# A change to a kernel

A Trainium2 kernel in raw Bass. Each change is traced through the code before it is run; then its result is given, and at the end why.

## The inputs

From the reference program:

~~~python
D_MODEL = 1024
BATCH = 1
SEQ = 512
DEPTH = 2
CHUNK = 64
MEM_LEN = 256
EPS = 1e-6
SC_DIM = 512
SC_WIDTH = 3
SSM_HEADS = 16
SSM_HEAD_DIM = 64
SSM_INNER = SSM_HEADS * SSM_HEAD_DIM
SSM_GROUPS = 2
SSM_STATE = 128
SSM_CONV = 4
SSM_CONV_DIM = SSM_INNER + 2 * SSM_GROUPS * SSM_STATE
GDN_HEADS = 8
GDN_DK = 128
GDN_DV = 128
GDN_CONV = 4
GDN_QK = GDN_HEADS * GDN_DK
GDN_V = GDN_HEADS * GDN_DV
SB_HEADS = 8
SB_HEAD_DIM = 64
SB_DIM = SB_HEADS * SB_HEAD_DIM
SB_BLOCK = 128
XA_HEADS = 4
XA_HEAD_DIM = D_MODEL // XA_HEADS
MOE_GROUPS = 4
MOE_EXPERTS_PER_GROUP = 8
MOE_EXPERTS = MOE_GROUPS * MOE_EXPERTS_PER_GROUP
MOE_TOPK = 2
MOE_FF = 512
MOE_BLOCK = 128
EVEN_SPLITS = (SC_DIM, 2 * SC_DIM, 3 * SC_DIM, 3 * SC_DIM + SSM_INNER, 3 * SC_DIM + SSM_INNER + SSM_CONV_DIM)
EVEN_IN = 3 * SC_DIM + SSM_INNER + SSM_CONV_DIM + SSM_HEADS
EVEN_MIX = SC_DIM + SSM_INNER
GDN_QKV = 2 * GDN_QK + GDN_V
ODD_IN = GDN_QKV + GDN_V + 2 * GDN_HEADS + 3 * SB_DIM
~~~

The reference program's inputs, by name, type and shape:

~~~text
x: float32 [1, 512, 1024]
mem: float32 [1, 256, 1024]
mem_norm: float32 [1024]
final_norm: float32 [1024]
norm_mix: float32 [2, 1024]
norm_xa: float32 [2, 1024]
norm_ffn: float32 [2, 1024]
xa_wq: float32 [2, 1024, 1024]
xa_wk: float32 [2, 1024, 1024]
xa_wv: float32 [2, 1024, 1024]
xa_wo: float32 [2, 1024, 1024]
moe_w_group: float32 [2, 1024, 4]
moe_b_group: float32 [2, 4]
moe_w_expert: float32 [2, 1024, 32]
moe_b_expert: float32 [2, 32]
moe_w_gate: float32 [2, 32, 1024, 512]
moe_w_up: float32 [2, 32, 1024, 512]
moe_w_down: float32 [2, 32, 512, 1024]
ev_w_in: float32 [1, 1024, 4112]
ev_sc_conv: float32 [1, 3, 512]
ev_ssm_conv_w: float32 [1, 4, 1536]
ev_ssm_conv_b: float32 [1, 1536]
ev_ssm_dt_bias: float32 [1, 16]
ev_ssm_a_log: float32 [1, 16]
ev_ssm_d: float32 [1, 16]
ev_ssm_norm: float32 [1, 1024]
ev_w_out: float32 [1, 1536, 1024]
od_w_in: float32 [1, 1024, 5648]
od_gdn_conv: float32 [1, 4, 3072]
od_gdn_dt_bias: float32 [1, 8]
od_gdn_a_log: float32 [1, 8]
od_gdn_norm: float32 [1, 128]
od_w_out: float32 [1, 1536, 1024]
~~~

## The kernel

This version passes the check below. Parts that the changes do not touch are left out, as marked.

~~~python
from contextlib import ExitStack
import numpy as np
import concourse.bass as bass
from concourse import mybir
F32, I32 = mybir.dt.float32, mybir.dt.int32
ALU = mybir.AluOpType
ACT = mybir.ActivationFunctionType
AX = mybir.AxisListType
P = 128
D = 1024
KD = D // P
SEQ = 512
NT = SEQ // P
# ... lines 14 to 17 left out
SSM_H, SSM_P, SSM_G, SSM_N = 16, 64, 2, 128
SSM_INNER = SSM_H * SSM_P
XBC = SSM_INNER + 2 * SSM_G * SSM_N
GH, GDK = 8, 128
# ... lines 22 to 32 left out
def constant_columns():
    r = np.arange(P)
    a, b = r[:, None], r[None, :]
    cols = {
        "ident": a == b,
        "upper": a <= b,
# ... lines 39 to 41 left out
        "ones": np.ones((P, P)),
# ... lines 43 to 55 left out
    at, parts, where = 0, [], {}
# ... lines 57 to 72 left out
def small_columns(i):
# ... lines 74 to 82 left out
    ab0 = 4 * GH * GDK
    cols["w_ab"] = weight_tiles(i["od_w_in"][0][:, ab0:ab0 + 2 * GH])
# ... lines 85 to 96 left out
class Ring:
    def __init__(self, banks, full, free):
        self.banks, self.full, self.free = banks, full, free
        self.filled = self.emptied = 0
    def fill(self):
        n = self.filled
        self.filled += 1
        return self.banks[n % len(self.banks)], n + 1
    def empty(self):
        n = self.emptied
        self.emptied += 1
        return self.banks[n % len(self.banks)], n + 1
    def all(self):
        return self.stored(self.filled)
    def stored(self, n):
        return n + len(self.banks)
# ... lines 113 to 122 left out
        self.slots, self.full, self.free = slots, full, free
# ... lines 124 to 145 left out
        self.arena = sb("arena", 20992)
# ... lines 147 to 150 left out
        self.R = Ring(self.banks[4:], self.sem("dve_bank_full"), self.sem("dve_bank_free"))
# ... lines 152 to 164 left out
    def c(self, name):
        at, n = self.cwhere[name]
        return self.constbuf[:, at:at + n]
    def s(self, name):
        at, n = self.swhere[name]
        return self.smallbuf[:, at:at + n]
    def at(self, off, n, **dims):
        v = self.arena[:, off:off + n]
        if dims:
            names = list(dims)
            v = v.rearrange(f"p ({' '.join(names)} x) -> p {' '.join(names)} x", **dims)
        return v
# ... lines 177 to 180 left out
class Norm:
# ... lines 182 to 235 left out
    def pe(self, pe):
        k = self.k
        for i in range(self.n):
            pe.wait_ge(self.hn, self.hn0 + i + 1)
            for half in range(2):
                bank, free = k.R.fill()
# ... lines 242 to 258 left out
class CrossAttention:
# ... lines 260 to 287 left out
    def pe(self, pe):
        k = self.k
        pe.wait_ge(k.R.free, k.R.all())
        for n in range(2):
# ... lines 292 to 294 left out
            for pair in range(2):
                bank, free = k.A.fill()
# ... lines 297 to 307 left out
        for n in range(2):
# ... lines 309 to 311 left out
            for m in range(4):
                bank, free = k.A.fill()
# ... lines 314 to 321 left out
        for i in range(NT):
            for hp in range(2):
                bank, free = k.A.fill()
# ... lines 325 to 331 left out
        for n in range(2):
# ... lines 333 to 335 left out
            for j in range(NM):
                bank, free = k.A.fill()
# ... lines 338 to 347 left out
        def weighted(hh):
            pe.wait_ge(k.R.free, pt_done[hh])
            pe.wait_ge(k.A.free, v_stored)
            for c in range(2):
                bank, free = k.A.fill()
# ... lines 353 to 358 left out
        for hh in range(XH):
            for j in range(NM):
                bank, free = k.R.fill()
# ... lines 362 to 372 left out
    def act(self, act):
# ... lines 374 to 387 left out
        for i in range(NT):
            for hp in range(2):
                bank, full = k.A.empty()
                act.wait_ge(self.mx, self.mx0 + 2 * i + hp + 1)
                for s in range(2):
                    hh = 2 * hp + s
                    ins = act.activation(self.prob[:, i, hh, :], bank[:, s * MEM:(s + 1) * MEM], ACT.Exp,
# ... lines 395 to 429 left out
    def normalise(self, dve, i):
        k = self.k
        dve.wait_ge(k.A.free, k.A.stored(self.a0 + 12 + 2 * i + 2))
# ... lines 433 to 440 left out
        slot, full, free = k.W.load()
# ... lines 442 to 451 left out
        slot, full, free = own.load()
# ... lines 453 to 459 left out
def project_rows(k, pe, tiles, between=None):
    blocks = [k.W.take() for _ in range(len(tiles) // 4)]
    for _, full, got in blocks:
        pe.wait_ge(full, got)
    for i in range(NT):
        for n in range(2):
            bank, free = k.R.fill()
# ... lines 467 to 505 left out
class Moe:
    DVE_STEPS = 1
    def __init__(self, k, l):
# ... lines 509 to 512 left out
        self.S = k.at(8192, 512, i=NT)
# ... lines 514 to 522 left out
        self.tmp = 14080
# ... lines 524 to 558 left out
    def further(self, eng, body, before=None, after=None):
# ... lines 560 to 615 left out
    def gate_up(self, pe, sg, g, wait, w, alone=False, free_first=False):
# ... lines 617 to 632 left out
    def down(self, pe, sg, g, wait, w, alone=False):
# ... lines 634 to 705 left out
    def pe(self, pe):
        k, sg = self.k, self.main
        self.norm.pe(pe)
        bank, free = k.R.fill()
        pe.wait_ge(k.R.free, free)
        pe.wait_ge(k.R.free, k.R.stored(k.R.filled - 1))
# ... lines 712 to 717 left out
        bank, free = k.R.fill()
        pe.wait_ge(k.R.free, free)
        pe.wait_ge(self.routed, self.routed0 + 1)
        for i in range(NT + 1):
            for j in range(min(i + 1, NT)):
                mm = pe.matmul(bank[:, i * NE:(i + 1) * NE], k.c("supper") if j == i else k.c("ones"),
# ... lines 724 to 763 left out
    def act(self, act):
# ... lines 765 to 768 left out
        act.activation(t["gexp"], t["gdiff"], ACT.Exp).then_inc(self.rexpd, 1)
        act.wait_ge(self.rexp, self.rexp0 + 2)
        act.activation(t["eexp"], t["ediff"], ACT.Exp).then_inc(self.rexpd, 1)
# ... lines 772 to 785 left out
    def route_tiles(self):
        k, at, out = self.k, self.tmp, {}
# ... lines 788 to 831 left out
    def route(self, dve):
        k, t, link = self.k, self.route_tiles(), self.k.dlink
        logits = t["logits"]
        bank, full = k.R.empty()
# ... lines 836 to 839 left out
        dve.wait_ge(k.R.free, k.R.stored(k.R.emptied))
        groups, experts = logits[:, :, 0:NG], logits[:, :, NG:NG + NE]
        link(dve.tensor_reduce(t["gmax"], groups, AX.X, ALU.max))
        dve.tensor_tensor(t["gdiff"], groups, spread(t["gmax"], NG), ALU.subtract).then_inc(self.rexp, 1)
# ... lines 844 to 852 left out
        dve.tensor_tensor(t["ediff"], t["m2"], t["m1"], ALU.subtract).then_inc(self.rexp, 1)
# ... lines 854 to 874 left out
        dve.sem_inc(self.routed, 1)
        bank, full = k.R.empty()
# ... lines 877 to 888 left out
        dve.sem_inc(k.R.free, 1)
# ... lines 890 to 916 left out
        self.further(dve, again, after=lambda: dve.drain().then_inc(self.more_done, 1))
# ... lines 918 to 955 left out
class Even:
# ... lines 957 to 960 left out
    def __init__(self, k):
# ... lines 962 to 983 left out
        (self.dt, self.adt, self.cum, self.ecum, self.tot, self.etot, self.toend, self.dte, self.t0,
         self.t1) = [small(j) for j in range(10)]
        self.ea = k.at(9984, 16)
# ... lines 987 to 1008 left out
    def pool(self, pool):
# ... lines 1010 to 1012 left out
        pool.wait_ge(k.R.free, k.R.stored(self.chunk_r(0)))
        upper = k.c("upper").unsqueeze(1).broadcast_to([P, 4, P])
        for i in range(NT):
# ... lines 1016 to 1018 left out
            def segment(hb):
# ... lines 1020 to 1022 left out
                pool.tensor_tensor(self.G[:, n % 2, :].rearrange("p (h t) -> p h t", h=4), upper,
# ... lines 1024 to 1034 left out
        self.memory.load(pool, k.R.free, k.R.stored(self.r0 + self.R_JOBS - 8 - MemoryRows.R_JOBS))
    def chunk_r(self, i):
        return self.r0 + 8 + 8 + 10 + 2 + 3 * i + 2 * max(i - 1, 0) + 2 * min(i, NT - 1)
    def pe(self, pe):
# ... lines 1039 to 1041 left out
        pe.sem_inc(k.W.free, len(self.PLACES))
        pe.wait_ge(k.R.free, k.R.all())
        def project(ring, w, m):
            bank, free = ring.fill()
# ... lines 1046 to 1060 left out
        def turned(m):
            pe.wait_ge(self.silu, m + 1)
            bank, free = k.R.fill()
# ... lines 1064 to 1068 left out
        bank, free = k.R.fill()
# ... lines 1070 to 1076 left out
        for m in range(12):
# ... lines 1078 to 1080 left out
            if m == 1:
                bank, free = k.R.fill()
# ... lines 1083 to 1085 left out
                pe.matmul(bank[:, 0:64], k.c("upper"), adt, start=True, stop=True)
                pe.matmul(bank[:, 64:128], k.c("ones"), adt, start=True, stop=True).then_inc(k.R.full, 1)
# ... lines 1088 to 1092 left out
        def z_rows(i, n):
            bank, free = k.A.fill()
# ... lines 1095 to 1100 left out
        for i in range(NT):
            tok = slice(i * P, (i + 1) * P)
            bank, free = k.R.fill()
# ... lines 1104 to 1109 left out
            def segment(hb):
                n = 4 * i + hb
                bank, free = k.A.fill()
# ... lines 1113 to 1126 left out
            if i:
                pe.wait_ge(self.state_ready, 2 * i)
                for g in range(SSM_G):
                    bank, free = k.R.fill()
# ... lines 1131 to 1135 left out
            bank, free = k.R.fill()
# ... lines 1137 to 1143 left out
            bank, free = k.R.fill()
# ... lines 1145 to 1148 left out
            if i < NT - 1:
                for g in range(SSM_G):
                    bank, free = k.R.fill()
# ... lines 1152 to 1155 left out
        for i in range(NT):
            pe.wait_ge(self.normed, i + 1)
            for half in range(2):
                bank, free = k.R.fill()
# ... lines 1160 to 1169 left out
    def act(self, act):
        k = self.k
        self.norm.act(act)
        for m in range(4):
            bank, full = k.A.empty()
            act.wait_ge(k.A.full, full)
            if m >= 2:
                act.wait_ge(k.R.free, k.R.stored(self.r0 + 8 + 2 * (m - 2) + 1))
# ... lines 1178 to 1185 left out
        act.activation(self.ea, k.s("a_log"), ACT.Exp).then_inc(self.dte_out, 1)
# ... lines 1187 to 1189 left out
        for m in range(12):
            if m == 3:
                act.wait_ge(self.cexp, 1)
                act.activation(self.ecum, self.cum, ACT.Exp).then_inc(self.dte_out, 1)
                act.activation(self.etot, self.tot, ACT.Exp).then_inc(self.dte_out, 1)
                act.wait_ge(self.cexp, 2)
                act.activation(self.toend, self.t1, ACT.Exp).then_inc(self.dte_out, 1)
# ... lines 1197 to 1210 left out
        def gate(i):
            act.wait_ge(k.A.free, k.A.stored(k.A.emptied))
            act.activation(self.z(i), self.z(i), ACT.Silu).then_inc(self.z_ready, 1)
        for i in range(NT):
# ... lines 1215 to 1217 left out
            for hb in range(4):
                bank, full = k.A.empty()
                act.wait_ge(k.A.full, full)
                act.activation(self.E[:, hb % 2, :], bank, ACT.Exp).then_inc(k.A.free, 1)
# ... lines 1222 to 1235 left out
    def dve(self, dve):
        k = self.k
        link = k.dlink
# ... lines 1239 to 1243 left out
        for m in range(4):
# ... lines 1245 to 1247 left out
            dve.wait_ge(k.A.free, k.A.stored(self.a0 + m + 1))
            dve.tensor_tensor(self.pad3[:, b, 2:2 + SEQ], self.cg[:, b, :], bank, ALU.mult).then_inc(k.R.free, 1)
            dve.wait_ge(k.R.free, k.R.stored(k.R.emptied))
# ... lines 1251 to 1263 left out
        bank, full = k.R.empty()
# ... lines 1265 to 1268 left out
        dve.wait_ge(k.R.free, k.R.stored(k.R.emptied))
        dve.sem_inc(self.dte_in, 1)
        dve.wait_ge(self.dte_out, 4)
        link(dve.scalar_tensor_tensor(self.dt, self.dt, 0.0, self.t0, ALU.max, ALU.add))
        ea = self.ea.unsqueeze(1).broadcast_to([P, NT, SSM_H])
        dve.scalar_tensor_tensor(self.adt, self.dt, -1.0, ea, ALU.mult, ALU.mult).then_inc(self.dt_first, 1)
        for m in range(12):
            dve.wait_ge(k.A.free, k.A.stored(self.a0 + 4 + m + 1))
# ... lines 1277 to 1283 left out
            if m == 1:
                bank, full = k.R.empty()
                dve.wait_ge(k.R.full, full)
                link(dve.tensor_copy(self.cum, bank[:, 0:64].rearrange("p (i h) -> p i h", i=NT)))
                dve.tensor_copy(self.tot, bank[:, 64:128].rearrange("p (i h) -> p i h", i=NT)).then_inc(k.R.free, 1)
                dve.wait_ge(k.R.free, k.R.stored(k.R.emptied))
                link(dve.tensor_tensor(self.t1, self.tot, self.cum, ALU.subtract))
                dve.sem_inc(self.cexp, 2)
# ... lines 1292 to 1296 left out
        upper = k.c("upper").unsqueeze(1).broadcast_to([P, SSM_G, P])
# ... lines 1298 to 1300 left out
        for i in range(NT):
# ... lines 1302 to 1306 left out
            dve.tensor_tensor(self.cb, bank[:, 0:256].rearrange("p (g t) -> p g t", g=2), upper,
                              ALU.mult).then_inc(k.R.free, 1)
            dve.wait_ge(k.R.free, k.R.stored(k.R.emptied))
            def weigh(hb):
                n = 4 * i + hb
                dve.wait_ge(k.A.free, k.A.stored(self.segment_turn(n) + 1))
# ... lines 1313 to 1317 left out
            if i:
# ... lines 1319 to 1324 left out
                dve.wait_ge(k.R.free, k.R.stored(k.R.emptied))
# ... lines 1326 to 1335 left out
            if i < NT - 1:
                for g in range(SSM_G):
                    st = self.state[:, g, :]
                    if i:
                        s3 = st.rearrange("p (h d) -> p h d", h=8)
                        link(dve.tensor_tensor(s3, s3, spread(self.etot[:, i, 8 * g:8 * g + 8], SSM_P), ALU.mult))
# ... lines 1342 to 1347 left out
                dve.wait_ge(k.R.free, k.R.stored(k.R.emptied))
                dve.sem_inc(self.state_ready, 2)
        dve.wait_ge(k.R.free, k.R.stored(k.R.emptied))
# ... lines 1351 to 1367 left out
def softplus_tail(act, x, src, done, base):
    act.activation(x, src, ACT.Abs).then_inc(done, 1)
    act.wait_ge(done, base + 1)
    act.activation(x, x, ACT.Exp, scale=-1.0).then_inc(done, 1)
# ... lines 1372 to 1374 left out
    return m.unsqueeze(1).broadcast_to([P, n, m.shape[1]])
def in_order(setup, level, scan):
    for part in range(4):
        setup(0, part)
    for c in range(NT):
        for l in range(1, LEVELS):
            level(c, l, 0)
            if c and l == 1:
                scan(c - 1, 0)
            level(c, l, 1)
            if c and l < 3:
                scan(c - 1, l)
            if c < NT - 1 and l > 2:
                setup(c + 1, l - 3)
    for part in range(3):
        scan(NT - 1, part)
def half_turns():
    a = [("column", t) for t in range(12)] + [("turned back", t) for t in range(8)]
    r = [("turned", t) for t in range(12)]
    def setup(c, part):
        if part == 0:
            a.extend([("decay", c), ("growth", c)])
        elif part == 1:
            r.extend([("kk", c), ("qk", c)])
        elif part == 2:
            a.extend([("L'", c), ("qk'", c)])
        else:
            a.append(("T0'", c))
    def level(c, l, step):
        for two in range(2):
            if step == 0:
                a.append(("LT", c, l, two))
            else:
                r.extend([("T", c, l, two), ("T'", c, l, two)] if l < LEVELS - 1 else [("T'", c, l, two)])
    def scan(c, part):
        if part == 0 and c:
            r.append(("kS", c))
        elif part == 1:
            a.append(("new", c))
        elif part == 2:
            r.extend([("o", c), ("S", c)] if c < NT - 1 else [("o", c)])
    in_order(setup, level, scan)
    a.extend(("gate", i) for i in range(NT))
    r.extend(("gated", i) for i in range(NT))
    return a, r
class Odd:
    A_TURNS, R_TURNS = half_turns()
    A_HALF, R_HALF = len(A_TURNS), len(R_TURNS)
    W_BLOCKS = 0
    PLACES = (1, 3, 4, 5, 2)
    A_JOBS = 2 * A_HALF + 12 + 8 * 5
    R_JOBS = 8 + 2 + 2 * R_HALF + 32 + 8 + MemoryRows.R_JOBS
    def __init__(self, k):
        self.k = k
        self.uT = k.at(0, 4096, k=KD)
        self.mixT = k.at(4096, 6144, k=MIXT)
        self.norm = Norm(k, lambda i: k.h[:, i, :], NT, k.s("g_mix1"), self.uT)
        self.memory = MemoryRows(k)
        self.qT = k.at(10240, 2048, h=4)
        self.kT = k.at(12288, 2048, h=4)
        self.ktok = k.at(14336, 2048, i=NT)
        self.vtok = k.at(16384, 2048, i=NT)
        self.qtok = k.at(6144, 2048, i=NT)
        self.xpad = k.at(18432, 2 * 516, b=2)
        self.acc = k.at(19464, 1024, b=2)
        self.sil = k.at(8192, 1024, b=2)
        self.sqr = k.at(9216, 1024, b=2)
        self.b = [k.at(8192 + 512 * j, 512, h=4) for j in range(4)] + [k.at(18432 + 512 * j, 512, h=4) for j in range(4)]
        self.state = k.at(20480, 512, h=4)
        per = lambda j: k.decays[:, 32 * j:32 * j + 32].rearrange("p (i h) -> p i h", i=NT)
        self.g, self.beta, self.egl, self.etot = per(0), per(1), per(2), per(3)
        tmp = lambda j: k.at(8192 + 32 * j, 32, i=NT)
        self.araw, self.braw, self.t0, self.cum, self.ebeta, self.den = [tmp(j) for j in range(6)]
        self.ea = k.at(8192 + 32 * 6, GH)
        self.sq = k.at(10240, 2048, m=4)
        self.sk = k.at(12288, 2048, m=4)
        self.sv = k.at(14336, 2048, i=NT)
        s = lambda n: k.sem(f"gdn_{n}")
        self.pads, self.conv, self.silu = s("pads"), s("convolved"), s("silu")
        self.gin, self.gout, self.gready, self.cin = s("gates_in"), s("gates_out"), s("decays_ready"), s("cum_in")
        self.squares, self.ssum, self.means, self.roots, self.recip, self.scaled = (
            s("squares"), s("square_sums"), s("means"), s("roots"), s("reciprocals"), s("scaled"))
        self.seg, self.edec, self.dmask, self.tinit, self.lmask, self.kd, self.rhs, self.done = (
            s("segments_in"), s("decayed_qk"), s("decay_masked"), s("inverse_begun"), s("level_masked"), s("k_decayed"),
            s("rhs_ready"), s("chunk_done"))
        self.gatedz = s("gated")
        t = lambda n: k.sem(f"stick_{n}")
        self.sa, self.se, self.ssp, self.sw, self.swm = (
            t("sizes"), t("softplus"), t("softplus_masked"), t("weights"), t("weights_masked"))
    def loads(self):
        w = self.k.dram["od_w_in"][0]
        cols = []
        for hf in range(2):
            cols += [512 * hf, 1024 + 512 * hf, 2048 + 512 * hf, 3072 + 512 * hf]
        base = 4 * GH * GDK + 2 * GH
        cols += [base, base + 512, base + 1024]
        for c in cols:
            yield w[:, c:c + 512].rearrange("(k p) n -> p k n", p=P)
        for j in range(3):
            yield self.k.dram["od_w_out"][0][j * 512:(j + 1) * 512, :].rearrange("(k p) n -> p k n", p=P)
    def sp(self, sp):
        load_own_ring(self.k, sp, "odd", self.w0, self.PLACES, self.loads(),
                      (self.k.A.free, self.k.A.stored(self.a0 + self.A_JOBS)))
    def A(self, hf, *key):
        return self.a0 + hf * self.A_HALF + self.A_TURNS.index(key)
    def R(self, hf, *key):
        return self.r0 + 10 + hf * self.R_HALF + self.R_TURNS.index(key)
    def stored_a(self, hf, *key):
        return self.k.A.stored(self.A(hf, *key) + 1)
    def stored_r(self, hf, *key):
        return self.k.R.stored(self.R(hf, *key) + 1)
    def buffers(self, c):
        if c % 2 == 0:
            return self.b
        slot = self.k.W6.slots[self.w0 % WSLOTS].rearrange("p (j h t) -> p j h t", j=8, h=4)
        return [slot[:, j, :, :] for j in range(8)]
    def stick_buffers(self):
        k = self.k
        slot = k.W6.slots[self.w0 % WSLOTS]
        return [k.at(16384, 1280), slot[:, 0:1280]], [k.at(17664, 1280), k.at(18944, 1280), slot[:, 1280:2560]]
    def pe(self, pe):
        k = self.k
        self.norm.pe(pe)
        k.W = own_ring(k, "odd", self.w0, self.PLACES)
        pe.sem_inc(k.W.free, len(self.PLACES))
        pe.wait_ge(k.R.free, k.R.all())
        bank, free = k.R.fill()
        pe.wait_ge(k.R.free, free)
        wab = k.s("w_ab").rearrange("p (k n) -> p k n", k=KD)
        for i in range(NT):
            for c in range(KD):
# ... lines 1506 to 1517 stand in the diff
            self.pe_gate(pe, hf)
        self.pe_stick(pe)
        project_rows(k, pe, [self.mixT[:, c, :] for c in range(MIXT)], self.memory.norm.pe)
        pe.drain().then_inc(k.W.free, k.W.owed)
        k.W = k.W6
    def block(self, pe):
        w, full, got = self.k.W.take()
        pe.wait_ge(full, got)
        return w.rearrange("p (k n) -> p k n", k=KD)
    def columns(self, pe, w, m):
        k = self.k
        bank, free = k.A.fill()
        pe.wait_ge(k.A.free, free)
        for c in range(KD):
            mm = pe.matmul(bank, w[:, c, m * P:(m + 1) * P], self.uT[:, c, :], start=c == 0, stop=c == KD - 1)
            k.W.first(mm)
        mm.then_inc(k.A.full, 1)
    def rows(self, pe, w, i):
        k = self.k
        bank, free = k.A.fill()
        pe.wait_ge(k.A.free, free)
        for c in range(KD):
            mm = pe.matmul(bank, self.uT[:, c, i * P:(i + 1) * P], w[:, c, :], start=c == 0, stop=c == KD - 1)
            k.W.first(mm)
        mm.then_inc(k.A.full, 1)
    def four(self, pe, ring, f, turn=None, heads=range(4)):
        assert turn is None or turn == ring.filled
        bank, free = ring.fill()
        pe.wait_ge(ring.free, free)
        for h in heads:
            mm = f(bank[:, h * P:(h + 1) * P], h)
        mm.then_inc(ring.full, 1)
    def pe_project(self, pe, hf):
        k = self.k
        def turned(t):
            pe.wait_ge(self.silu, 12 * hf + t + 1)
            self.four(pe, k.R, lambda out, i: pe.transpose(out, self.sil[:, t % 2, i * P:(i + 1) * P], k.c("ident")))
        for t in range(12):
# ... lines 1556 to 1561 stand in the diff
                turned(t - 2)
        turned(10)
        turned(11)
        for kind, x in enumerate((self.qtok, self.ktok)):
            pe.wait_ge(self.scaled, 8 * hf + 4 * kind + 4)
            for h in range(4):
                self.four(pe, k.A, lambda out, i: pe.transpose(out, x[:, i, h * P:(h + 1) * P], k.c("ident")))
    def pe_setup(self, pe, hf, c, part):
        k, n, b = self.k, 4 * hf + c, self.buffers(c)
        tok = slice(c * P, (c + 1) * P)
        if part == 0:
            for key, lhs, rhs in (("decay", "upper", b[1]), ("growth", "ones", b[0])):
                assert k.A.filled == self.A(hf, key, c)
                bank, free = k.A.fill()
                pe.wait_ge(k.A.free, free)
                pe.wait_ge(self.seg, 2 * n + 2)
                pe.matmul(bank, k.c(lhs), rhs.rearrange("p h t -> p (h t)"), start=True, stop=True).then_inc(k.A.full, 1)
        elif part == 1:
            if c == 0:
                pe.wait_ge(k.A.free, self.stored_a(hf, "turned back", 7))
            self.four(pe, k.R, lambda out, h: pe.matmul(out, self.kT[:, h, tok], self.kT[:, h, tok], start=True,
                                                        stop=True), self.R(hf, "kk", c))
            self.four(pe, k.R, lambda out, h: pe.matmul(out, self.qT[:, h, tok], self.kT[:, h, tok], start=True,
                                                        stop=True), self.R(hf, "qk", c))
        elif part == 2:
            pe.wait_ge(k.R.free, self.stored_r(hf, "qk", c))
            self.four(pe, k.A, lambda out, h: pe.transpose(out, b[0][:, h, :], k.c("ident")), self.A(hf, "L'", c))
            self.four(pe, k.A, lambda out, h: pe.transpose(out, b[2][:, h, :], k.c("ident")), self.A(hf, "qk'", c))
        else:
            pe.wait_ge(self.tinit, n + 1)
            self.four(pe, k.A, lambda out, h: pe.transpose(out, b[6][:, h, :], k.c("ident")), self.A(hf, "T0'", c))
    def pe_level(self, pe, hf, c, l, step):
        k, n, b = self.k, 4 * hf + c, self.buffers(c)
        product = lambda x, y: lambda out, h: pe.matmul(out, x[:, h, :], y[:, h, :], start=True, stop=True)
        for two in range(2):
            heads = range(2 * two, 2 * two + 2)
            if step == 0:
                pe.wait_ge(self.lmask, 6 * n + l)
                if l > 1:
                    pe.wait_ge(k.R.free, self.stored_r(hf, "T", c, l - 1, two))
                self.four(pe, k.A, product(b[2], b[6]), self.A(hf, "LT", c, l, two), heads)
                continue
            if l > 1:
                pe.wait_ge(k.R.free, self.stored_r(hf, "T'", c, l - 1, two))
            pe.wait_ge(k.A.free, self.stored_a(hf, "LT", c, l, two))
            if l < LEVELS - 1:
                self.four(pe, k.R, product(b[7], b[0]), self.R(hf, "T", c, l, two), heads)
            self.four(pe, k.R, product(b[0], b[7]), self.R(hf, "T'", c, l, two), heads)
    def pe_scan(self, pe, hf, c, part):
        k, n, b, state = self.k, 4 * hf + c, self.buffers(c), self.state
        if part == 0:
            if c:
                pe.wait_ge(self.edec, 2 * n + 2)
                pe.wait_ge(self.done, n)
                self.four(pe, k.R, lambda out, h: pe.matmul(out, b[5][:, h, :], state[:, h, :], start=True, stop=True),
                          self.R(hf, "kS", c))
        elif part == 1:
            pe.wait_ge(k.R.free, self.stored_r(hf, "T'", c, LEVELS - 1, 1))
            pe.wait_ge(self.rhs, n + 1)
            self.four(pe, k.A, lambda out, h: pe.matmul(out, b[7][:, h, :], b[6][:, h, :], start=True, stop=True),
                      self.A(hf, "new", c))
        else:
            pe.wait_ge(k.A.free, self.stored_a(hf, "new", c))
            def out_rows(out, h):
                if c:
                    pe.matmul(out, b[4][:, h, :], state[:, h, :], start=True, stop=False)
                return pe.matmul(out, b[3][:, h, :], b[0][:, h, :], start=c == 0, stop=True)
            self.four(pe, k.R, out_rows, self.R(hf, "o", c))
# ... lines 1630 to 1633 left out
    def pe_gate(self, pe, hf):
# ... lines 1635 to 1639 left out
        for i in range(NT):
            pe.wait_ge(self.gatedz, 4 * hf + i + 1)
            bank, free = k.R.fill()
            pe.wait_ge(k.R.free, free)
            for j in range(4):
                mm = pe.transpose(bank[:, j * P:(j + 1) * P], self.vtok[:, i, j * P:(j + 1) * P], k.c("ident"))
                k.W.first(mm)
            mm.then_inc(k.R.full, 1)
    def width(self, kt):
        return SEQ - kt * P
    def span(self, x, kt):
        at = sum(self.width(j) for j in range(kt))
        return x[:, at:at + self.width(kt)]
    def pe_stick(self, pe):
        k = self.k
        pe.wait_ge(k.R.free, k.R.all())
        for _ in range(2):
            w = self.block(pe)
            for m in range(4):
                self.columns(pe, w, m)
            k.W.owed += 1
        w = self.block(pe)
        for i in range(NT):
            self.rows(pe, w, i)
        k.W.owed += 1
        pe.wait_ge(k.A.free, k.A.all())
        sps, lgs = self.stick_buffers()
        def logits(hh):
            m, at = hh // 2, SBD * (hh % 2)
            for kt in reversed(range(NT)):
                bank, free = k.A.fill()
                pe.wait_ge(k.A.free, free)
                pe.matmul(bank[:, 0:self.width(kt)], self.sk[at:at + SBD, m, kt * P:(kt + 1) * P],
                          self.sq[at:at + SBD, m, kt * P:SEQ], start=True, stop=True).then_inc(k.A.full, 1)
        def between(hh):
            for j, kt in enumerate(reversed(range(NT))):
                pe.wait_ge(self.ssp, 4 * hh + j + 1)
                bank, free = k.R.fill()
                pe.wait_ge(k.R.free, free)
                for later in range(kt, NT):
                    mm = pe.matmul(bank[:, (later - kt) * P:self.width(kt)],
                                   k.c("lower") if later == kt else k.c("ones"), self.span(sps[hh % 2], later),
                                   start=later == kt, stop=later == NT - 1)
                mm.then_inc(k.R.full, 1)
        def values(hh):
            pe.wait_ge(self.swm, 4 * hh + 4)
            at = SBD * (hh % 2)
            bank, free = k.A.fill()
            pe.wait_ge(k.A.free, free)
            for kt in range(NT):
                mm = pe.matmul(bank[at:at + SBD, kt * P:SEQ], self.sv[:, kt, hh * SBD:(hh + 1) * SBD],
                               self.span(lgs[hh % 3], kt), start=kt == 0, stop=kt == NT - 1)
            mm.then_inc(k.A.full, 1)
        logits(0)
        for hh in range(SBH):
            if hh < SBH - 1:
                logits(hh + 1)
            between(hh)
            if hh:
                values(hh - 1)
        values(SBH - 1)
        pe.wait_ge(k.A.free, k.A.all())
        pe.wait_ge(k.R.free, k.R.all())
    def act(self, act):
        k = self.k
        self.norm.act(act)
        act.activation(self.ea, k.s("gdn_alog"), ACT.Exp).then_inc(self.gout, 1)
# ... lines 1707 to 1715 stand in the diff
                       for f in (self.act_setup, self.act_level, self.act_scan)))
            self.act_gate(act, hf)
        self.act_stick(act)
        self.memory.norm.act(act)
    def act_project(self, act, hf):
        k = self.k
        w = k.s("gdn_conv")
        act.wait_ge(self.pads, hf + 1)
        def silu(t):
            n = 12 * hf + t
            act.wait_ge(self.conv, n + 1)
            if t >= 2:
# ... lines 1728 to 1733 stand in the diff
            bank, full = k.A.empty()
            act.wait_ge(k.A.full, full)
            if t >= 2:
                act.wait_ge(self.silu, 12 * hf + t - 1)
            tile = 8 * (t // 4) + 4 * hf + t % 4
            act.activation(self.xpad[:, t % 2, 3:3 + SEQ], bank, ACT.Copy)
            act.activation(self.acc[:, t % 2, :], bank, ACT.Copy,
                           scale=w[:, 4 * tile + 3:4 * tile + 4]).then_inc(k.A.free, 1)
            if t:
                silu(t - 1)
        silu(11)
        for x in (self.qT, self.kT):
            for h in range(4):
                bank, full = k.A.empty()
                act.wait_ge(k.A.full, full)
                act.activation(x[:, h, :], bank, ACT.Copy).then_inc(k.A.free, 1)
    def act_store(self, act, dst, func=ACT.Copy):
        k = self.k
        bank, full = k.A.empty()
        act.wait_ge(k.A.full, full)
        act.activation(dst, bank.rearrange("p (h t) -> p h t", h=4), func).then_inc(k.A.free, 1)
    def act_setup(self, act, hf, c, part):
        n, b = 4 * hf + c, self.buffers(c)
        if part == 0:
            if hf or c > 1:
                act.wait_ge(self.done, max(n - 1, 4 * hf))
            self.act_store(act, b[2], ACT.Exp)
            self.act_store(act, b[3], ACT.Exp)
        elif part == 2:
            self.act_store(act, b[1])
            act.wait_ge(self.edec, 2 * n + 2)
            self.act_store(act, b[3])
        elif part == 3:
            self.act_store(act, b[7])
    def act_level(self, act, hf, c, l, step):
        if step == 0:
            for two in range(2):
                bank, full = self.k.A.empty()
                act.wait_ge(self.k.A.full, full)
                heads = slice(2 * two, 2 * two + 2)
                act.activation(self.buffers(c)[0][:, heads, :], bank.rearrange("p (h t) -> p h t", h=4)[:, heads, :],
                               ACT.Copy).then_inc(self.k.A.free, 1)
    def act_scan(self, act, hf, c, part):
        if part == 1:
            self.act_store(act, self.buffers(c)[0])
    def act_gate(self, act, hf):
        k = self.k
        act.wait_ge(self.done, 4 * hf + 4)
        for i in range(NT):
            bank, full = k.A.empty()
            act.wait_ge(k.A.full, full)
            if i >= 2:
                act.wait_ge(self.gatedz, 4 * hf + i - 1)
            act.activation(self.b[4 + i % 2], bank.rearrange("p (h t) -> p h t", h=4), ACT.Silu).then_inc(k.A.free, 1)
            if i == 1:
                act.wait_ge(self.means, 2 * hf + 2)
                act.activation(k.stat[:, 16:32], k.stat[:, 16:32], ACT.Sqrt).then_inc(self.roots, 1)
    def act_stick(self, act):
        k = self.k
        for x, scale in ((self.sq, SBD ** -0.5), (self.sk, 1.0)):
            for m in range(4):
                bank, full = k.A.empty()
                act.wait_ge(k.A.full, full)
                act.activation(x[:, m, :], bank, ACT.Copy, scale=scale).then_inc(k.A.free, 1)
        for i in range(NT):
            bank, full = k.A.empty()
            act.wait_ge(k.A.full, full)
            act.activation(self.sv[:, i, :], bank, ACT.Copy).then_inc(k.A.free, 1)
        def store_values(hh):
            at = SBD * (hh % 2)
            bank, full = k.A.empty()
            act.wait_ge(k.A.full, full)
            act.activation(self.mixT[at:at + SBD, 8 + hh // 2, :], bank[at:at + SBD, :], ACT.Copy).then_inc(k.A.free, 1)
        r0 = self.r0 + 10 + 2 * self.R_HALF
        sps, lgs = self.stick_buffers()
        def softplus(hh):
            for kt in reversed(range(NT)):
                bank, full = k.A.empty()
                act.wait_ge(k.A.full, full)
                act.activation(self.span(lgs[hh % 3], kt), bank[:, 0:self.width(kt)], ACT.Copy).then_inc(k.A.free, 1)
            for j, kt in enumerate(reversed(range(NT))):
                act.wait_ge(self.sa, 4 * hh + j + 1)
                sp = self.span(sps[hh % 2], kt)
                act.activation(sp, sp, ACT.Exp, scale=-1.0).then_inc(self.se, 1)
            for j, kt in enumerate(reversed(range(NT))):
                act.wait_ge(self.se, 8 * hh + j + 1)
                sp = self.span(sps[hh % 2], kt)
                act.activation(sp, sp, ACT.Ln, bias=1.0).then_inc(self.se, 1)
        softplus(0)
        for hh in range(SBH):
            if hh < SBH - 1:
                softplus(hh + 1)
            for j, kt in enumerate(reversed(range(NT))):
                act.wait_ge(k.R.free, k.R.stored(r0 + 4 * hh + j + 1))
                lt = self.span(lgs[hh % 3], kt)
                act.activation(lt, lt, ACT.Exp).then_inc(self.sw, 1)
            if hh:
                store_values(hh - 1)
        store_values(SBH - 1)
    def dve(self, dve):
        k, link = self.k, self.k.dlink
        self.norm.dve(dve)
        bank, full = k.R.empty()
        dve.wait_ge(k.R.full, full)
        raw = bank[:, 0:64].rearrange("p (i n) -> p i n", i=NT)
        bias = k.s("gdn_dtb").unsqueeze(1).broadcast_to([P, NT, GH])
        link(dve.tensor_tensor(self.araw, raw[:, :, 0:GH], bias, ALU.add))
        dve.tensor_copy(self.braw, raw[:, :, GH:2 * GH]).then_inc(k.R.free, 1)
        dve.wait_ge(k.R.free, k.R.stored(k.R.emptied))
        dve.sem_inc(self.gin, 1)
        dve.wait_ge(self.gout, 5)
        link(dve.scalar_tensor_tensor(self.t0, self.araw, 0.0, self.t0, ALU.max, ALU.add))
        ea = self.ea.unsqueeze(1).broadcast_to([P, NT, GH])
# ... lines 1847 to 1860 stand in the diff
                       for f in (self.dve_setup, self.dve_level, self.dve_scan)))
            self.dve_gate(dve, hf)
        self.dve_stick(dve)
        add_rows(k, dve, self.memory.norm.dve)
    def dve_project(self, dve, hf):
        k, link = self.k, self.k.dlink
        w = k.s("gdn_conv")
        dve.memset(self.xpad[:, :, 0:3], 0.0).then_inc(self.pads, 1)
        dve.wait_ge(self.pads, hf + 1)
        def store(t):
            bank, full = k.R.empty()
            dve.wait_ge(k.R.full, full)
            dst = (self.qtok, self.ktok, self.vtok)[t // 4]
            dve.tensor_copy(dst[:, :, (t % 4) * P:(t % 4 + 1) * P],
                            bank.rearrange("p (i f) -> p i f", i=NT)).then_inc(k.R.free, 1)
        for t in range(12):
            dve.wait_ge(k.A.free, self.stored_a(hf, "column", t))
            tile = 8 * (t // 4) + 4 * hf + t % 4
            for j in range(3):
                ins = dve.scalar_tensor_tensor(self.acc[:, t % 2, :], self.xpad[:, t % 2, j:j + SEQ],
                                               w[:, 4 * tile + j:4 * tile + j + 1], self.acc[:, t % 2, :], ALU.mult,
                                               ALU.add)
                if j < 2:
# ... lines 1884 to 1889 stand in the diff
                self.reduce_square(dve, 12 * hf + n, k.stat[:, 16 + 4 * n:20 + 4 * n])
            if t == 10:
                dve.wait_ge(self.ssum, 12 * hf + 8)
                dve.tensor_scalar(k.stat[:, 16:48], k.stat[:, 16:48], EPS, None, ALU.add).then_inc(self.means, 1)
                dve.wait_ge(self.roots, 2 * hf + 1)
                link(dve.reciprocal(k.stat[:, 16:48], k.stat[:, 16:48]))
                dve.tensor_scalar(k.stat[:, 16:32], k.stat[:, 16:32], GDK ** -0.5, None,
                                  ALU.mult).then_inc(self.recip, 1)
        store(10)
        store(11)
    def reduce_square(self, dve, n, dst):
        dve.wait_ge(self.squares, n + 1)
        dve.tensor_reduce(dst, self.sqr[:, n % 2, :].rearrange("p (h d) -> p h d", h=4), AX.X,
                          ALU.add).then_inc(self.ssum, 1)
    def dve_setup(self, dve, hf, c, part):
        k, n, b, link = self.k, 4 * hf + c, self.buffers(c), self.k.dlink
        tok = slice(c * P, (c + 1) * P)
        if part == 1:
            dve.wait_ge(k.A.free, self.stored_a(hf, "growth", c))
            dve.tensor_tensor(b[4], self.qT[:, :, tok], b[3], ALU.mult).then_inc(self.edec, 1)
            dve.tensor_tensor(b[5], self.kT[:, :, tok], b[3], ALU.mult).then_inc(self.edec, 1)
            bank, full = k.R.empty()
            dve.wait_ge(k.R.full, full)
            dve.wait_ge(self.dmask, 2 * n + 2)
            dve.scalar_tensor_tensor(b[0].rearrange("p h t -> p (h t)"), bank, -1.0,
                                     b[0].rearrange("p h t -> p (h t)"), ALU.mult, ALU.mult).then_inc(k.R.free, 1)
            bank, full = k.R.empty()
            dve.wait_ge(k.R.full, full)
            dve.tensor_tensor(b[2], bank.rearrange("p (h t) -> p h t", h=4), b[2], ALU.mult).then_inc(k.R.free, 1)
        elif part == 2:
            dve.wait_ge(k.R.free, self.stored_r(hf, "kk", c))
            link(dve.tensor_tensor(b[6], b[0], over_heads(k.c("below0")), ALU.mult))
            dve.tensor_tensor(b[6], b[6], over_heads(k.c("ident")), ALU.add).then_inc(self.tinit, 1)
    def dve_level(self, dve, hf, c, l, step):
        k, b = self.k, self.buffers(c)
        if step == 1:
            for two in range(2):
                heads = slice(2 * two, 2 * two + 2)
                for t in (b[6], b[7]) if l < LEVELS - 1 else (b[7],):
                    bank, full = k.R.empty()
                    dve.wait_ge(k.R.full, full)
                    dve.tensor_tensor(t[:, heads, :], t[:, heads, :],
                                      bank.rearrange("p (h t) -> p h t", h=4)[:, heads, :],
                                      ALU.add).then_inc(k.R.free, 1)
    def dve_scan(self, dve, hf, c, part):
        k, n, b, link, state = self.k, 4 * hf + c, self.buffers(c), self.k.dlink, self.state
        four = lambda bank: bank.rearrange("p (h t) -> p h t", h=4)
        heads = slice(4 * hf, 4 * hf + 4)
        if part == 0:
            v = self.vtok[:, c, :].rearrange("p (h d) -> p h d", h=4)
            dve.wait_ge(k.A.full, self.A(hf, "LT", c, LEVELS - 1, 1) + 1)
            if c:
                bank, full = k.R.empty()
                dve.wait_ge(k.R.full, full)
                dve.tensor_tensor(b[6], v, four(bank), ALU.subtract).then_inc(k.R.free, 1)
                dve.wait_ge(k.R.free, self.stored_r(hf, "kS", c))
                v = b[6]
            dve.tensor_tensor(b[6], v, spread(self.beta[:, c, heads], P), ALU.mult).then_inc(self.rhs, 1)
        elif part == 2:
            bank, full = k.R.empty()
            dve.wait_ge(k.R.full, full)
            dve.tensor_copy(self.vtok[:, c, :], bank).then_inc(k.R.free, 1)
            if c < NT - 1:
                if c:
                    link(dve.tensor_tensor(state, state, spread(self.etot[:, c, heads], P), ALU.mult))
                bank, full = k.R.empty()
                dve.wait_ge(k.R.full, full)
# ... lines 1957 to 1960 left out
            dve.wait_ge(k.R.free, k.R.stored(k.R.emptied))
            dve.sem_inc(self.done, 1)
    def dve_gate(self, dve, hf):
        k, link = self.k, self.k.dlink
# ... lines 1965 to 1976 left out
    def dve_stick(self, dve):
        k, link = self.k, self.k.dlink
# ... lines 1979 to 1981 left out
        def sizes(hh):
            for j, kt in enumerate(reversed(range(NT))):
                dve.wait_ge(k.A.free, k.A.stored(a0 + 4 * hh + max(hh - 2, 0) + j + 1))
# ... lines 1985 to 1994 left out
        for hh in range(SBH):
            if hh < SBH - 1:
                sizes(hh + 1)
            for kt in reversed(range(NT)):
# ... lines 1999 to 2001 left out
                dve.tensor_tensor(lt, lt, bank[:, 0:self.width(kt)], ALU.subtract).then_inc(k.R.free, 1)
# ... lines 2003 to 2008 left out
    def pool(self, pool):
        k = self.k
        for hf in range(2):
# ... lines 2012 to 2023 left out
            pool.wait_ge(self.gready, 1)
# ... lines 2025 to 2035 left out
        self.memory.load(pool, k.A.free, k.A.stored(self.a0 + self.A_JOBS))
# ... lines 2037 to 2040 left out
    def pool_setup(self, pool, hf, c, part):
        k, n, b = self.k, 4 * hf + c, self.buffers(c)
        heads = slice(4 * hf, 4 * hf + 4)
        if part == 0:
# ... lines 2045 to 2050 left out
            pool.tensor_tensor(b[0], over_heads(k.c("upper")), g, ALU.mult).then_inc(self.seg, 1)
# ... lines 2052 to 2066 left out
    def pool_scan(self, pool, hf, c, part):
        n, b = 4 * hf + c, self.buffers(c)
        if part == 0 and c < NT - 1:
            pool.wait_ge(self.lmask, 6 * n + 6)
            kt = self.ktok[:, c, :].rearrange("p (h d) -> p h d", h=4)
            pool.tensor_tensor(b[1], kt, spread(self.egl[:, c, slice(4 * hf, 4 * hf + 4)], P),
# ... lines 2073 to 2089 left out
def build_program(nc, dram, consts, small, which=STAGES):
    with ExitStack() as ctx:
# ... lines 2092 to 2103 left out
        dchain, achain, pchain = k.sem("dve_chain"), k.sem("act_chain"), k.sem("pool_chain")
# ... lines 2105 to 2124 left out
        def _(pe):
            pe.sem_inc(k.W.free, WSLOTS)
# ... lines 2127 to 2134 left out
        def _(act):
            k.alink = Links(act, achain)
            act.sem_inc(k.A.free, len(k.A.banks))
            act.wait_ge(ready, 48)
            for n, st in enumerate(plan):
                if n:
                    between(act, n)
                assert k.A.emptied == st.a0, (n, k.A.emptied, st.a0)
                st.act(act)
                if isinstance(st, (Even, Odd, CrossAttention)) and isinstance(plan[n + 1], (CrossAttention, Moe)):
                    end = st.r0 + st.R_JOBS
                    memory = 0 if isinstance(st, CrossAttention) else MemoryRows.R_JOBS
                    plan[n + 1].norm.early(act, lambda i: k.R.stored(end - 6 + 2 * i - (memory if i < 2 else 0)))
        @block.vector
        def _(dve):
            k.dlink = Links(dve, dchain)
            dve.sem_inc(k.R.free, len(k.R.banks))
            for name in ("pair", "more0", "more1"):
                if f"{name}_sc_added" in k.sems:
                    dve.sem_inc(k.sem(f"{name}_sc_added"), 2)
            dve.wait_ge(ready, 48)
            for n, st in enumerate(plan):
                if n:
                    between(dve, n)
                assert k.R.emptied == st.r0, (n, k.R.emptied, st.r0)
# ... lines 2160 to 2177 left out
~~~

## The check

Each version is built for the chip and then run in the instruction-level simulator with its race detector on. The run must end, and the outputs must be finite and agree with the reference within bounds. A version can fail by a data race, a semaphore race, a deadlock, NaN or inf, wrong values, a read of memory that it has not written, or a refusal by the build. The simulator fills memory that was never written with NaN and refuses most reads of bytes that still belong to an earlier tile.

## Change 1, to the kernel above

~~~diff
--- before.py
+++ after.py
@@ -1506,12 +1506,6 @@
                 mm = pe.matmul(bank[:, i * 16:(i + 1) * 16], self.uT[:, c, i * P:(i + 1) * P], wab[:, c, :],
                                start=c == 0, stop=c == KD - 1)
         mm.then_inc(k.R.full, 1)
-        bank, free = k.R.fill()
-        pe.wait_ge(k.R.free, free)
-        pe.wait_ge(self.cin, 1)
-        g = self.g.rearrange("p i h -> p (i h)")
-        pe.matmul(bank[:, 0:32], k.c("upper"), g, start=True, stop=True)
-        pe.matmul(bank[:, 32:64], k.c("ones"), g, start=True, stop=True).then_inc(k.R.full, 1)
         for hf in range(2):
             self.pe_project(pe, hf)
             in_order(*(lambda c, *part, f=f: f(pe, hf, c, *part) for f in (self.pe_setup, self.pe_level, self.pe_scan)))
@@ -1556,6 +1550,13 @@
             if t % 4 == 0:
                 w = self.block(pe)
             self.columns(pe, w, t % 4)
+            if (hf, t) == (0, 1):
+                bank, free = k.R.fill()
+                pe.wait_ge(k.R.free, free)
+                pe.wait_ge(self.cin, 1)
+                g = self.g.rearrange("p i h -> p (i h)")
+                pe.matmul(bank[:, 0:32], k.c("upper"), g, start=True, stop=True)
+                pe.matmul(bank[:, 32:64], k.c("ones"), g, start=True, stop=True).then_inc(k.R.full, 1)
             if t % 4 == 3:
                 k.W.owed += 1
             if t >= 2:
@@ -1707,9 +1708,6 @@
         act.wait_ge(self.gin, 1)
         softplus_tail(act, self.t0, self.araw, self.gout, 1)
         act.activation(self.ebeta, self.braw, ACT.Exp, scale=-1.0).then_inc(self.gout, 1)
-        act.wait_ge(self.gin, 2)
-        act.activation(self.egl, self.egl, ACT.Exp).then_inc(self.gout, 1)
-        act.activation(self.etot, self.etot, ACT.Exp).then_inc(self.gout, 1)
         for hf in range(2):
             self.act_project(act, hf)
             in_order(*(lambda c, *part, f=f: f(act, hf, c, *part)
@@ -1728,6 +1726,10 @@
                 act.wait_ge(k.R.full, self.R(hf, "turned", t - 2) + 1)
             act.activation(self.sil[:, t % 2, :], self.acc[:, t % 2, :], ACT.Silu).then_inc(self.silu, 1)
         for t in range(12):
+            if (hf, t) == (0, 3):
+                act.wait_ge(self.gin, 2)
+                act.activation(self.egl, self.egl, ACT.Exp).then_inc(self.gout, 1)
+                act.activation(self.etot, self.etot, ACT.Exp).then_inc(self.gout, 1)
             if t == 11:
                 act.wait_ge(self.means, 2 * hf + 1)
                 act.activation(k.stat[:, 16:48], k.stat[:, 16:48], ACT.Sqrt).then_inc(self.roots, 1)
@@ -1847,14 +1849,6 @@
         dve.scalar_tensor_tensor(self.g, self.t0, -1.0, ea, ALU.mult, ALU.mult).then_inc(self.cin, 1)
         link(dve.tensor_scalar(self.den, self.ebeta, 1.0, None, ALU.add))
         link(dve.reciprocal(self.beta, self.den))
-        bank, full = k.R.empty()
-        dve.wait_ge(k.R.full, full)
-        link(dve.tensor_copy(self.cum, bank[:, 0:32].rearrange("p (i h) -> p i h", i=NT)))
-        dve.tensor_copy(self.etot, bank[:, 32:64].rearrange("p (i h) -> p i h", i=NT)).then_inc(k.R.free, 1)
-        dve.wait_ge(k.R.free, k.R.stored(k.R.emptied))
-        dve.tensor_tensor(self.egl, self.etot, self.cum, ALU.subtract).then_inc(self.gin, 1)
-        dve.wait_ge(self.gout, 7)
-        dve.sem_inc(self.gready, 1)
         for hf in range(2):
             self.dve_project(dve, hf)
             in_order(*(lambda c, *part, f=f: f(dve, hf, c, *part)
@@ -1884,6 +1878,16 @@
                     link(ins)
                 else:
                     ins.then_inc(self.conv, 1)
+            if (hf, t) == (0, 1):
+                bank, full = k.R.empty()
+                dve.wait_ge(k.R.full, full)
+                link(dve.tensor_copy(self.cum, bank[:, 0:32].rearrange("p (i h) -> p i h", i=NT)))
+                dve.tensor_copy(self.etot, bank[:, 32:64].rearrange("p (i h) -> p i h", i=NT)).then_inc(k.R.free, 1)
+                dve.wait_ge(k.R.free, k.R.stored(k.R.emptied))
+                dve.tensor_tensor(self.egl, self.etot, self.cum, ALU.subtract).then_inc(self.gin, 1)
+            if (hf, t) == (0, 4):
+                dve.wait_ge(self.gout, 7)
+                dve.sem_inc(self.gready, 1)
             if t >= 2:
                 store(t - 2)
             for n in {6: (0, 1), 7: (2, 3), 10: (4, 5, 6, 7)}.get(t, ()):
~~~

### Trace

1. Hunks in diff order.
 - PE `pe`: the cumulative-sum block (one R bank, wait `cin` 1, two matmuls on `g`) leaves the place before the `hf` loop.
 - PE `pe_project`: the same block appears at `(hf, t) == (0, 1)`, after `columns` and before `turned`.
 - ACT `act`: the wait for `gin` 2 and the two Exp on `egl` and `etot` leave the place before the loop.
 - ACT `act_project`: the same three lines appear at the top of trip t=3.
 - DVE `dve`: the bank read into `cum` and `etot`, the `egl` subtraction (`gin` +1), the wait `gout` 7 and the `gready` increment leave.
 - DVE `dve_project`: the bank work appears at t=1 after the taps; the wait and `gready` at t=4.

2. R ring count. The norm fills 8 banks (`R_JOBS = 8 + 2 + ...`), then the raw gate bank is job 8. The moved block becomes job 9 on PE at t=1. The first `turned` is issued at t=2, so it is job 10, and `self.R(hf, "turned", 0)` is `r0 + 10`. On DVE the moved `k.R.empty()` runs at t=1 and `store(0)` at t=2, so it too takes job 9. Both sides agree, and the asserts on ring positions still see the same numbers.

3. Can the moved PE block block PE for ever? It waits for `cin` 1, which `dve.scalar_tensor_tensor(self.g, ...).then_inc(self.cin, 1)` raises before `dve_project`. That needs `gout` 5: the `ea` Exp, softplus tail and `ebeta` Exp on ACT, all before `act_project`. The tail's last increment is in an omitted line; the old code reached 5 before the removed Exps, whose two increments give the 7. No cycle arises here.

4. Can ACT hang at t=3? It waits for `gin` 2: the first is `dve.sem_inc(self.gin, 1)`, the second follows DVE's subtraction at t=1. DVE needs the column 1 store (ACT t=1) and the PE bank (PE t=1). Both precede ACT t=3. Before its t=3 block ACT ran `silu(1)` in trip 2, which needs `conv` 2, raised by DVE's last tap before its moved block. This closes.

5. Can DVE hang at t=4? `gout` 7 comes from ACT at the top of t=3. DVE t=4 taps already need column 4 from ACT t=4, which is later in ACT's stream than those Exps, so the wait adds no cycle. Pool waits for `gready` 1 after omitted lines; what Pool does before that cannot be seen, and no printed line makes trips 0 to 4 depend on Pool work behind that wait.

6. New neighbours of the moved Exp pair. `egl` and `etot` lie in `k.decays` at columns 64 and 96, outside the arena. DVE writes `etot`, and then `egl` whose completion raises `gin`. The wait `k.R.stored(k.R.emptied)` stands between the `etot` copy and the subtraction, so the subtraction and the later Exp see both. `beta` sits in `decays` as well and is not touched by the move. These accesses are ordered.

7. Addresses of the scratch tiles. `tmp = lambda j: k.at(8192 + 32 * j, 32, i=NT)` gives `araw` 8192, `braw` 8224, `t0` 8256, `cum` 8288 to 8320, `ebeta` 8320, `den` 8352; `ea` is at 8384. `self.sil = k.at(8192, 1024, b=2)` gives `sil[:, 0, :]` 8192 to 8704 and `sil[:, 1, :]` 8704 to 9216. So `cum` lies inside `sil` slot 0, as do the other scratch tiles. Question: does the projection use `sil` slot 0 while `cum` is live?

8. For the tiles other than `cum`: `araw`, `t0`, `den`, `ebeta` and `ea` are last used by DVE before `dve_project`, with `link` after the reciprocal. `silu(0)` waits for `conv` 1, which DVE raises by the last tap of t=0, behind that work; `g`'s completion also sits behind linked instructions. For these the old scratch dies before slot 0 is written.

9. For `cum`, first trips by hand. ACT t=0 writes `xpad` slot 0 and `acc` slot 0, raising A.free. DVE t=0 runs three taps, the third with `.then_inc(self.conv, 1)`: `conv` is 1. ACT t=1 copies column 1 into `xpad` and `acc` slot 1, raising A.free, then calls `silu(0)`: n=0, `act.wait_ge(self.conv, 0 + 1)` is met, the `if t >= 2` wait is skipped, and `act.activation(self.sil[:, 0, :], ...)` writes 8192 to 8704.

10. DVE t=1 waits only for the column 1 store, runs three taps, waits `k.R.full` for the PE bank, and then `tensor_copy(self.cum, ...)` writes 8288 to 8320; the subtraction then reads them. Does any wait put that write before or after `silu(0)`? DVE waits on A.free (raised by the `acc` copy, issued before `silu(0)`) and R.full (raised by PE after `columns` 1 and `cin`). Neither follows the `silu(0)` activation. In the other direction, `silu(0)` waits only for `conv` 1, raised before DVE's t=1. PE reaches its moved block without any `silu` wait, since `turned(0)` comes at t=2. The two writes are unordered, on different engines, over the same 32 columns.

11. Before, `conv` 1 ordered this, since DVE's block stood ahead of `dve_project`, and so did the removed ACT wait for `gin` 2: it stood ahead of `act_project`, so every `silu` followed the subtraction that last reads `cum`. At its new place, the top of t=3, `silu(0)` (trip 1) and `silu(1)` (trip 2) have already been issued. The Trainium skill's overview states that the engines run in parallel and synchronise only through semaphores, so no implicit order helps.

12. Further consequence. `turned(0)` on PE waits `silu` 1 and reads all of slot 0, also without order against the `cum` write. If `cum` lands after the Silu, 32 columns of q's first head carry sums; if before, `egl` may be computed from Silu values. Finite wrong values would follow, but the conflict itself is met at the first overlapping write.

13. Forecast. Ring indices, waits and `gin`/`gout` counts are consistent, so a hang is unlikely. The certain fault on every schedule is the unordered pair: the DVE copy into `cum` and its read, against ACT's `silu(0)` write to `sil` slot 0. The race detector should report it before any comparison of outputs, so a data race ranks ahead of wrong values.

Verdict before the run: it fails with a data race (chance of passing: 3 in 100).

### Result

The version failed with a data race.

~~~text
RaceCondition: Single-core race (core 0)
WRITE(arena) without proper synchronization with prior op WRITE(arena) which is Activation instruction #239, but this WRITE is only synchronized with Activation instructions through #238.
Prior Instruction I-6971 : ACT Activation wait:S[gdn_convolved]>=1 out=[dt.float32@arena_set+8192:[[20992, 128], [1, 512]]] in=[dt.float32@arena_set+19464:[[20992, 128], [1, 512]], 0, 1, 0] func=ActivationFunctionType.Silu  update:S[gdn_silu]++1
Current Instruction I-8916 : DVE TensorCopy wait:S[dve_bank_full]>=116 out=[dt.float32@arena_set+8288:[[20992, 128], [1, 32]]] in=[dt.float32@bank7_set:[[512, 128], [1, 32]]]  update:S[dve_chain]++1
~~~

## Trying a fix

Steps 9 to 11 found this. The prior write is ACT's `silu(0)` at arena 8192, waiting only for `gdn_convolved` 1; the current one is DVE's copy into `cum` at 8288. `silu(0)` must wait for `gin` 2; relocating `cum` would rest on unseen space.

~~~diff
--- before.py
+++ after.py
@@ -1723,4 +1723,6 @@
             n = 12 * hf + t
             act.wait_ge(self.conv, n + 1)
+            if n == 0:
+                act.wait_ge(self.gin, 2)
             if t >= 2:
                 act.wait_ge(k.R.full, self.R(hf, "turned", t - 2) + 1)
~~~

`gin` 2 is raised by the subtraction, the last reader of `cum`, so the first write to `sil` slot 0 follows both accesses. The new risk is a deadlock. DVE's trip 1 needs column 1, whose store ACT issues before `silu(0)`, and the PE bank, which needs no `silu`; so no cycle closes. The moved blocks and ring positions stay. A second fault behind the first is possible in left-out Pool lines, but no printed line points to one. Chance of passing: 93 in 100.

The patched version passed the check.

The run confirms that `silu(0)` behind `gin` 2 removes the race without deadlock; the patched version was not run on a chip. The patch cures the fault. It gives up the overlap of `silu(0)`, and of ACT's work behind it, with the moved `cum` work, and leaves the t=3 wait redundant. "Unseen space" is false inside this stage: `self.qT = k.at(10240, 2048, h=4)` is printed, and ACT fills it after trip 11, behind `gin` 2. `cum` could likely stand there; Pool's left-out lines are unchecked.

## Why change 1 failed

The rule, from the message and the code, is that two engines' accesses to the same columns, at least one of them a write, need a semaphore path. In the earlier kernel `act.wait_ge(self.gin, 2)` stood ahead of `act_project` and gave that path to every Silu. A chip could also give wrong values: the Trainium skill's overview calls unsynchronised access between engines a real hazard. Which write lands last there is not run.

The trace in hindsight. The forecast before the run was right. Step 10 decided it, on step 7's addresses: DVE's waits reach only the column 1 store and the PE bank, while `silu(0)` waits for `conv` 1. The bank in the message likely fits the ring's indexing too, but the stage's `r0` is not printed, so it does not check step 2's job 9: the wait value 116 means ring job 115, and 115 modulo 4 is 3, the last if the R ring has four banks.

Steps 3 and 5 leaned on left-out lines, the end of `softplus_tail` and Pool's early code; step 6 leaned on `k.decays`, whose allocation is not printed; step 8 leaned on `link`, whose class is not printed. Step 8's list also leaves out `braw`, whose last printed reader is ACT's `ebeta` Exp; DVE waits for `gout` 5, which counts that Exp, before it raises the `conv` 1 that `silu(0)` needs. The patched version keeps the waits of the moved blocks, adds one on ACT, and ends, so it bears out the deadlock reasoning of steps 3 to 5. Step 12's PE read of slot 0 waits for `silu` 1 and is therefore now ordered behind the subtraction as well.

To carry over. When a block is moved later past a wait that stood ahead of a loop, check whether its scratch buffers alias buffers the loop uses, and whether waits still order the block's accesses and the loop's on those bytes, in a direction that leaves each value intact until its last read.
